# A change to a kernel

A Trainium2 kernel in Tile. Each change is traced through the code before it is run; then its result is given, and at the end why.

## The inputs

From the reference program:

~~~python
D_MODEL = 1024
BATCH = 1
SEQ = 1024
DEPTH = 2
DEC_BATCH = 1
DEC_SEQ = 32
PAST_LEN = 256
CHUNK = 64
N_MIXERS = 2
N_SGU_LAYERS = (DEPTH + 1) // 2
N_POOL_LAYERS = DEPTH // 2
D_SGU = 2 * D_MODEL
SGU_GROUPS = 8
SGU_GROUP_DIM = D_SGU // SGU_GROUPS
SGU_LEN = 128
POOL_WINDOWS = (2, 4, 8, 16)
POOL_GROUPS = len(POOL_WINDOWS)
POOL_GROUP_DIM = D_MODEL // POOL_GROUPS
POOL_MAX_W = max(POOL_WINDOWS)
POOL_STATE = POOL_MAX_W - 1
D_FF = 4 * D_MODEL
N_MOD = 6
EPS = 1e-6
kernel_name = "hybrid_sgu_pool_stream_encoder_step"
_drawn_inputs = setup_inputs
def setup_inputs(seed: int = 0) -> dict:
    key = jax.random.key(seed)
    ks = jax.random.split(key, 20)
    f32 = jnp.float32
    nrm = lambda k, shape, s=1.0: (jax.random.normal(k, shape, f32) * s)
    return {
        "x_prompt": nrm(ks[0], (BATCH, SEQ, D_MODEL)),
        "x_sample": nrm(ks[1], (DEC_BATCH, DEC_SEQ, D_MODEL)),
        "cache_pool": nrm(ks[2], (N_POOL_LAYERS, DEC_BATCH, POOL_STATE, D_MODEL)),
        "c_prompt": nrm(ks[3], (BATCH, D_MODEL)),
        "c_sample": nrm(ks[4], (DEC_BATCH, D_MODEL)),
        "g_norm": 1.0 + nrm(ks[5], (DEPTH, 4, D_MODEL), 0.05),
        "w_ada": nrm(ks[6], (DEPTH, D_MODEL, N_MOD * D_MODEL), 0.5 * D_MODEL ** -0.5),
        "b_ada": nrm(ks[7], (DEPTH, N_MOD * D_MODEL), 0.02),
        "sgu_w_in": nrm(ks[8], (N_SGU_LAYERS, D_MODEL, 2 * D_SGU), D_MODEL ** -0.5),
        "sgu_g_v": 1.0 + nrm(ks[9], (N_SGU_LAYERS, D_SGU), 0.05),
        "sgu_w_s": nrm(ks[10], (N_SGU_LAYERS, SGU_GROUPS, SGU_LEN, SGU_LEN), SGU_LEN ** -0.5),
        "sgu_b_s": 1.0 + nrm(ks[11], (N_SGU_LAYERS, SGU_GROUPS, SGU_LEN), 0.1),
        "sgu_w_out": nrm(ks[12], (N_SGU_LAYERS, D_SGU, D_MODEL), D_SGU ** -0.5),
        "pool_w_grp": nrm(ks[13], (N_POOL_LAYERS, POOL_GROUPS, POOL_GROUP_DIM, POOL_GROUP_DIM), POOL_GROUP_DIM ** -0.5),
        "pool_scale": 1.0 + nrm(ks[14], (N_POOL_LAYERS, D_MODEL), 0.1),
        "ffn_w_up": nrm(ks[15], (DEPTH, D_MODEL, D_FF), D_MODEL ** -0.5),
        "ffn_w_down": nrm(ks[16], (DEPTH, D_FF, D_MODEL), D_FF ** -0.5),
    }
def setup_inputs(seed=0):
    import zlib
    import numpy as np
    out = dict(_drawn_inputs(seed))
    spreads = {}
    factors = {}
    for name, (base, spread) in spreads.items():
        noise = np.random.default_rng([zlib.crc32(name.encode()), seed]).standard_normal(out[name].shape)
        drawn = base * np.exp(spread * noise) if base else spread * noise
        out[name] = __import__('jax').numpy.asarray(drawn.astype(out[name].dtype))
    for name, factor in factors.items():
        out[name] = (out[name] * factor).astype(out[name].dtype)
    return out
~~~

## The kernel

This version passes the check below. Parts that the changes do not touch are left out, as marked.

~~~python
from collections import deque
from contextlib import ExitStack
import concourse.bass as bass
import concourse.tile as tile
from concourse import mybir
from concourse.masks import make_identity
from concourse._compat import with_exitstack
F32 = mybir.dt.float32
F32R = mybir.dt.float32r
AF = mybir.ActivationFunctionType
ALU = mybir.AluOpType
AX = mybir.AxisListType
P = 128
D = 1024
KB = D // P
# ... lines 16 to 20 left out
HALO = 16
NV = 2
TILES = [(0, 384, 0), (384, 384, 0), (768, 256, DEC)]
NT = len(TILES)
# ... lines 25 to 39 left out
    b_ada,
    sgu_w_in,
    sgu_g_v,
    sgu_w_s,
    sgu_b_s,
    sgu_w_out,
    pool_w_grp,
    pool_scale,
    ffn_w_up,
    ffn_w_down,
    y_prompt,
    y_sample,
    state_pool_prompt,
    state_sgu_sample,
    state_pool_sample,
):
    nc = tc.nc
    act = nc.scalar.activation
    mm = nc.tensor.matmul
    time = {"pe": 0.0, "dve": 0.0}
    def tick(us):
        time["pe"] += us
        time["dve"] = max(time["dve"], time["pe"] - 4.0)
    def on_dve(op, fixed, rate):
        def run(out, *args, **kw):
            n = 1
            for k in out.shape[1:]:
                n *= k
            time["dve"] += fixed + n / rate
            return op(out, *args, **kw)
        return run
    tt = on_dve(nc.vector.tensor_tensor, 0.07, 950.0)
    stt = on_dve(nc.vector.scalar_tensor_tensor, 0.13, 950.0)
    ts = on_dve(nc.vector.tensor_scalar, 0.13, 1900.0)
    turn32 = on_dve(nc.vector.transpose, 0.06, 880.0)
    def pool(name, **kw):
        return ctx.enter_context(tc.tile_pool(name=name, bufs=1, reuse_waits="tile", **kw))
    const = pool("const")
    work = pool("work")
    psum = pool("psum", space=bass.MemoryType.PSUM)
    dram = pool("dram", space=bass.MemoryType.DRAM)
    ncol = [p + s for _, p, s in TILES]
    segs = [
        [(0, p, 0)] + ([(p, s, 1)] if s else []) for _, p, s in TILES
    ]
    hh = [None] * NT
    hl = [None] * NT
    def acc_tile(t):
        where = const if t < NT - 1 else work
        kw = {} if t < NT - 1 else {"tag": "acc", "bufs": 1}
        return where.tile([P, KB, HALO + ncol[t]], F32, name=f"acc{t}", **kw)
# ... lines 91 to 96 stand in the diff
    make_identity(nc, ident)
    onesr = const.tile([P, P], F32R, name="ones")
    ones = onesr.bitcast(F32)
    quad = const.tile([P, 32], F32, name="quad")
    nc.vector.tensor_reduce(
        out=quad, in_=ident.rearrange("p (c m) -> p m c", m=32), op=ALU.add, axis=AX.X
    )
    part = const.tile([P, 4, NV, 8], F32, name="part")
    inv = const.tile([P, 32], F32, name="inv")
    epsT = const.tile([P, 1], F32, name="eps")
    nc.vector.memset(epsT, EPS * D / P)
    for i in range(16):
        nc.vector.memset(inv[:, i : i + 1], 1.0 / (i + 1))
    def A(t, kb, c0=0, w=None):
        w = ncol[t] - c0 if w is None else w
        return acc[t][:, kb, HALO + c0 : HALO + c0 + w]
    def room(part, t, name, dtype=F32):
        return work.tile([P, KB, ncol[t]], dtype, tag=f"h{part}{t}", bufs=1, name=name)
    def ps_up(name):
        return psum.tile([P, 512], F32, tag="pu", bufs=2, name=name)
    def ps_dn(name):
        return psum.tile([P, 512], F32, tag="pd", bufs=3, name=name)
    def ps_ms(name):
        return psum.tile([P, 512], F32, tag="pm", bufs=3, name=name)
    def t_m(name):
        return work.tile([P, 384], F32, tag="m", bufs=3, name=name)
    def t_c(name):
        return work.tile([P, 384], F32, tag="c", bufs=3, name=name)
    def t_hid(kind, name, dtype=F32R):
        return work.tile([P, 384], dtype, tag="h" + kind, bufs=5, name=name)
    def t_st(name):
        return work.tile([P, 4], F32, tag="st", bufs=6, name=name)
    junk1 = t_st("junk")[:, 0:1]
    def t_x(name, shape):
        return work.tile(shape, F32, tag="x3", bufs=3, name=name)
    def t_raw(name):
        return work.tile([P, 1024], F32, tag="raw", bufs=RAW_SLOTS, name=name)
    one = t_hid("h", "one", F32)
    nc.vector.memset(one[:, :P], 1.0)
    nc.vector.tensor_copy(onesr, one[:, :P])
    rows = [
        [(g_norm.rearrange("l f (k p) -> (l f k) p", p=P), 64)],
        [(b_ada.rearrange("l (k p) -> (l k) p", p=P), 96)],
        [
            (c_prompt.rearrange("o (k p) -> (o k) p", p=P), 8),
            (c_sample.rearrange("o (k p) -> (o k) p", p=P), 8),
            (pool_scale.rearrange("o (k p) -> (o k) p", p=P), 8),
            (sgu_g_v.rearrange("o (k p) -> (o k) p", p=P), 16),
        ],
    ]
    vec_rows = [t_hid("l", f"row{i}", F32) for i in range(3)]
# ... lines 148 to 151 left out
    def load_vectors(queue, i, part):
        at = sum(k for _, k in rows[i][: part.start])
        for ap, k in rows[i][part]:
            queue.dma_start(vec_rows[i][at : at + k, :P], ap)
            at += k
    csil = const.tile([P, KB, NV], F32, name="csil")
    csil32 = work.tile([P, NV, 256], F32, tag="aa", bufs=2, name="csil32").rearrange(
        "p v (k m) -> p (v k) m", m=32
    )[:, 0:KB, :]
# ... lines 161 to 164 left out
        raw = vec_rows[2]
# ... lines 166 to 171 left out
        for raw, v in zip(vec_rows, vecs):
# ... lines 173 to 193 left out
    def add_ada(l, j):
        sl, q = j // 2, j % 2
        ada_last[(l, sl)] = len(stream)
        stream.append(
            (
                "ada",
# ... lines 200 to 206 left out
    ada_last = {}
    slots = deque(range(LENT - W_SLOTS, LENT))
    slots.rotate(LENT + 4)
    lent = {"left": LENT, "called": False}
    held = {}
# ... lines 212 to 225 left out
    def w_free(key):
        for i in held.pop(key):
            if i >= 0 and lent["called"]:
                lent["left"] -= 1
            else:
                slots.append(i)
    def w_call():
        lent["called"] = True
        for i in [i for i in slots if i >= 0]:
            slots.remove(i)
            lent["left"] -= 1
    def w_back():
        assert not lent["left"]
        lent.update(left=LENT, called=False)
        ring.clear()
        slots.extend(range(LENT))
    def add_wide(l, j):
        sl, q = j // 4, j % 4
        ada_last[(l, 2 * sl)] = ada_last[(l, 2 * sl + 1)] = len(stream)
# ... lines 245 to 254 left out
    def add_x(b):
        if b < 8:
            ap = x_prompt[0, b * P : (b + 1) * P, :]
        else:
            ap = x_sample[0]
        stream.append(("x", b, ap, None))
    def v_item(p, q):
        return (
            ("v", p, q),
            sgu_w_in[0][q * 256 : (q + 1) * 256, SGU + p * 512 : SGU + (p + 1) * 512].rearrange(
                "(k p) f -> p k f", p=P
            ),
            (2, 512),
        )
    def w_vpiece(p):
        for q in range(4):
            add_w(*v_item(p, q))
    def w_groups(n):
        gs, _ = mixes[n]
        for g in gs:
            for k in range(2):
                f = 2 * g + k
                add_w(
                    ("u", n, g, k),
                    sgu_w_in[0][:, f * P : (f + 1) * P].rearrange("(k p) f -> p k f", p=P),
                    (8, P),
                )
        for q in range(2):
            for g in gs:
                add_w(
                    ("o", n, g, q),
                    sgu_w_out[0][g * 256 : (g + 1) * 256, q * 512 : (q + 1) * 512].rearrange(
                        "(k p) d -> p k d", p=P
                    ),
                    (2, 512),
                )
    def w_upair(p):
        for j in range(4):
            f = 4 * p + j
            add_w(
                ("up", ("u", p), j),
                sgu_w_in[0][:, f * P : (f + 1) * P].rearrange("(k p) f -> p k f", p=P),
                (8, P),
                ("one", "two")[j % 2],
            )
        for q in range(4):
            add_w(
                ("dn", ("u", p), q),
                sgu_w_out[0][p * 512 : (p + 1) * 512, q * 256 : (q + 1) * 256].rearrange(
                    "(j p) d -> p j d", p=P
                ),
                (4, 256),
# ... lines 307 to 317 stand in the diff
                ("up", n, j),
                ffn_w_up[l][:, f * P : (f + 1) * P].rearrange("(k p) f -> p k f", p=P),
                (8, P),
                ("one", "two")[j % 2] if tiles == PAIR else "w",
            )
            if j % 2 == 1:
                one_ada()
        w = 256 // m
        for q in range(4 * m):
            add_w(
                ("dn", n, q),
                ffn_w_down[l][c * 512 : (c + m) * 512, q * w : (q + 1) * w].rearrange(
                    "(j p) d -> p j d", p=P
                ),
                (4 * m, w),
                "seven" if tiles == PAIR and (l, c) in SEVEN else "w",
            )
            one_ada()
    every = list(range(NT))
    PAIR = every[:2]
    passes = [(0, 0, [0], 1), (0, 0, [1], 1)]
    passes += [(0, c, PAIR, 1) for c in range(1, 8)]
    passes += [(0, c, [NT - 1], 2) for c in (0, 2, 4, 6)]
    passes += [(1, 0, [0], 1), (1, 0, [1], 1)]
    passes += [(1, c, PAIR, 1) for c in range(1, 8)]
# ... lines 343 to 349 stand in the diff
            add, l, j = rest.pop(0)
            add(l, j)
    for b in range(3):
        add_x(b)
    for q in range(4):
        for j in (8 + 2 * q, 9 + 2 * q, 2 * q, 2 * q + 1):
            add_ada(0, j)
        add_w(*v_item(0, q))
        if q == 0:
            for b in range(3, 6):
                add_x(b)
    first_ada = len(stream)
    for q in range(4):
        add_w(*v_item(1, q))
        if q < 3:
            add_x(6 + q)
    rest += [(add_ada, 0, j) for j in range(16, 40)] + [(add_wide, 0, j) for j in range(40, 48)]
    some_ada(8)
    for p in range(2, 4):
        w_vpiece(p)
        some_ada(8)
    rest += [(add_wide, 1, j) for j in (*range(8, 16), *range(8), *range(16, 48))]
    mixes = [((4, 5), every[:1]), ((6, 7), every[:1]), ((0, 1), every[2:]), ((2, 3), every[2:])]
    mixes += [((4, 5), every[1:]), ((6, 7), every[1:])]
    for n in range(len(mixes)):
        w_groups(n)
        if n == 1:
            for p in UPAIRS:
                w_upair(p)
                some_ada(3)
        if n > 3:
# ... lines 381 to 389 stand in the diff
    worder = [s[1] for s in stream if s[0] in ("w", "one", "two", "seven")]
    wpos = {k: i for i, k in enumerate(worder)}
    for _, key, _, _ in [s for s in stream if s[0] == "two"]:
        for x in ("A1", "A22", "S31", "S24"):
            wpos[("up", key[1], key[2] // 2, x)] = wpos[key]
    for _, key, _, _ in [s for s in stream if s[0] == "seven"]:
        for x in ("A1", "A22", "S31", "S24"):
            wpos[(*key, x)] = wpos[key]
    raws = {}
    loads = {}
    landed = {}
    LANDING = 5.0
    last_copy = [None]
    def behind_copy():
        return ExitStack() if last_copy[0] is None else tc.issue_after(last_copy[0])
    state = {"kept": 0, "issued": 0, "next": 0, "raw": 0, "used": 0, "folds": 0}
    deferred = []
    def in_raw(k):
        kind, key = stream[k][:2]
        return kind != "x" and not (kind == "ada" and k < first_ada)
    x_rows = [
        room("h", t, f"x_rows{t}")
        .rearrange("p k n -> p (k n)")
        .rearrange("p (b k n) -> p b k n", k=KB, n=P if t < NT - 1 else 32)
        for t in range(NT)
    ]
    junk = room("l", NT - 1, "xsq")
    def issue():
        while state["issued"] < len(stream):
            k = state["issued"]
            kind, key, ap, shape = stream[k]
            if in_raw(k):
                if state["raw"] == RAW_SLOTS:
                    return
                state["raw"] += 1
                r = t_raw(f"raw{k}")
            elif kind == "x":
                r = x_rows[min(key // 3, NT - 1)]
                r = r[:, key % 3] if key < 6 else r
            else:
                r = w_tile(f"raw{k}")
            if kind == "x" and key < 6:
                i = nc.sync.dma_start(r, ap.rearrange("t (k n) -> t k n", n=P))
            elif kind == "x":
                for j in range(ap.shape[0] // 32):
                    for a in range(4):
                        i = nc.sync.dma_start(
                            r[32 * a : 32 * a + 32, 4 * (key - 6) + j],
                            ap[32 * j : 32 * j + 32].rearrange("s (k a m) -> s a k m", a=4, m=32)[:, a],
                        )
            else:
                i = nc.sync.dma_start(r.rearrange("p (a b) -> p a b", a=shape[0]), ap)
# ... lines 442 to 444 left out
            state["issued"] += 1
# ... lines 446 to 458 left out
    def quads(n, j, r1, r2):
# ... lines 460 to 463 left out
        def second():
# ... lines 465 to 467 left out
            for at, x in ((512, a21), (0, a11)):
                w = slice(at, at + 512)
# ... lines 470 to 472 left out
        def third():
# ... lines 474 to 476 left out
            state["raw"] -= 1
        def fourth():
            w_split(key("A22"), a22, 512)
            state["raw"] -= 1
        subs.extend([(2, first), (2, second), (2, third), (1, fourth)])
    def sevens(key, r):
# ... lines 483 to 502 left out
        def fourth():
            parts("A22", a22, 256)
            state["raw"] -= 1
# ... lines 506 to 533 left out
        slot = {1: (0, 0), 2: (1, 1), 4: (2, 2), 5: (3, 3)}.get(which)
# ... lines 535 to 546 left out
    def do_ada_pe(l, sl, q, r):
        if q == 0:
            ada_acc[0] = ps_ms(f"ada{l}_{sl}")
# ... lines 550 to 581 left out
                work.tile([P, 512], F32, tag="aa", bufs=2, name=f"aa{l}_{sl}_{w}_{i}")
# ... lines 583 to 585 left out
        aa = ada_acc[0]
# ... lines 587 to 599 left out
    def turn_sums(l, sl, r, w, aa):
        ns = w // 256
        i = sl * ns % 4
        if i == 0 and state["folds"]:
# ... lines 604 to 616 left out
        state["folds"] = 1
        def fold():
            state["folds"] = 0
            pa = ps_ms(f"ada{l}_{sl}")
# ... lines 621 to 634 left out
    def defer(step, us=None):
        at = 0.0 if us is None else max(time["pe"], time["dve"]) + us
        deferred.append((at, step))
    def run_deferred(force=False):
        n = len(deferred)
        while n > 0 and (force or deferred[0][0] <= time["pe"]):
# ... lines 641 to 644 left out
    def x_turn(b, r):
        t = b // 3
        c0 = (b - 3 * t) * P
        for half in range(2):
# ... lines 649 to 652 left out
            dst = acc[t][:, half * 4 : half * 4 + 4, HALO + c0 : HALO + c0 + P]
# ... lines 654 to 667 left out
    def stream_ready():
        k = state["next"]
        if k >= len(stream):
            return False
        if subs:
            return len(slots) - state["kept"] >= subs[0][0]
        return len(slots) - state["kept"] >= {"w": 2, "one": 2, "two": 2, "seven": 1}.get(stream[k][0], 0)
    def stream_step():
        if not subs and stream[state["next"]][0] == "one":
            issue()
            state["next"] += 1
        k = state["next"]
# ... lines 680 to 682 left out
        if kind in ("two", "seven"):
# ... lines 684 to 688 left out
            if not subs:
                state["next"] += 1
# ... lines 691 to 704 left out
        elif kind == "ada":
# ... lines 706 to 712 left out
        state["next"] += 1
        if in_raw(k):
            state["raw"] -= 1
        issue()
    def stream_waits():
        kind, key = stream[state["next"]][:2]
        main = kind in ("w", "one", "two", "seven")
        near = main and wpos[key] <= state["used"] + 2
        if last_copy[0] is not None and not near and time["pe"] < landed.get(state["next"], 1e9):
            return True
        if main:
            return bool(fillers) and wpos[key] > state["used"] + 5 and time["dve"] > time["pe"] + 1.0
        return kind in ("ada", "wide") and time["dve"] > time["pe"] + 0.5
    def need_w(key):
        state["used"] = max(state["used"], wpos[key])
        while key not in witem:
# ... lines 729 to 731 left out
    def need_ada(l, which):
        k = max(ada_last[(l, which * 4 + i)] for i in range(4))
        while state["next"] <= k:
# ... lines 735 to 743 left out
    def pull(force=False):
# ... lines 745 to 751 left out
        else:
            f = next((f for f in list(fillers)[:2] if open_(f)), None)
            if f is None:
                return False
        try:
            step = next(f[1])
# ... lines 758 to 765 left out
    def weave(streams=1):
        if streams:
            n = 0
            run_deferred()
            while n < streams and stream_ready() and not stream_waits():
                turn = bool(subs) and stream[state["next"]][0] == "wide"
                stream_step()
                n += not turn
        while time["dve"] < time["pe"] - slack[0] and fillers:
            if not pull():
                break
    def finish(tag):
        while any(f[0] == tag for f in fillers):
# ... lines 779 to 801 left out
    class Stat:
        def __init__(self, t, tag, split=True, small=False):
            self.t, self.tag, self.n, self.split, self.small = t, tag, ncol[t], split, small
            self.todo = []
        def square_small(self, k, src):
# ... lines 807 to 817 left out
            if k + w == KB:
# ... lines 819 to 822 left out
        def add_small(self):
            while self.todo:
# ... lines 825 to 834 left out
        def square(self, k, src=None):
# ... lines 836 to 865 left out
            if k + w == KB and self.split:
# ... lines 867 to 887 left out
    def residual(st, l, cf, tag, out, store=True, stat=True, loads=None, r=None, small=False):
        t = st.t
        n = ncol[t]
        xos = {}
        def load(k2):
            xos[k2] = t_x(f"xo_{tag}_{k2}", [P, 2, n])
            i = nc.sync.dma_start(xos[k2], xd[t][:, 2 * k2 : 2 * k2 + 2, :])
            if loads is not None:
                loads.append(i.ins)
        if r is None:
            got = []
            yield from st.finish(got)
            r = got[0]
        st2 = Stat(t, tag + "x", small=small)
        for half in range(2):
            for k2 in (2 * half, 2 * half + 1):
                load(k2)
            for k2 in (2 * half, 2 * half + 1):
# ... lines 906 to 917 left out
                a = acc[t][:, 2 * k2 : 2 * k2 + 2, HALO:]
# ... lines 919 to 922 left out
        if store:
            nc.sync.dma_start(xd[t], acc[t][:, :, HALO:])
        out.append(st2)
    def modulate(st, l, cf, sh, keep=False):
        t = st.t
        got = []
        yield from st.finish(got)
        yield from apply(t, l, cf, sh, got[0])
    def apply(t, l, cf, sh, r, keep=False):
        hh[t] = room("h", t, f"hh{l}_{cf}_{t}", F32R)
        hl[t] = room("l", t, f"hl{l}_{cf}_{t}", F32R)
        parts = [[(k, *seg) for seg in segs[t]] for k in range(KB)]
        if keep and len(segs[t]) == 1:
            parts = [parts[k] + parts[k + 1] for k in range(0, KB, 2)]
        for part in parts:
            xs = []
            for k, c0, w, v in part:
                x = A(t, k, c0, w)
                a = t_m(f"mt{t}_{k}_{v}")[:, :w] if keep else x
                stt(
                    out=a,
                    in0=x,
                    scalar=coef[:, l, cf, v, k : k + 1],
                    in1=r[:, c0 : c0 + w],
                    op0=ALU.mult,
                    op1=ALU.mult,
                )
                xs.append(a)
            if keep:
                yield False
            for i, (a, (k, c0, w, v)) in enumerate(zip(xs, part)):
                if keep and i > 0:
                    yield False
                b = mod[:, l, sh * 8 + k, v : v + 1]
                act(out=hh[t][:, k, c0 : c0 + w], in_=a, func=AF.Identity, bias=b, scale=1.0)
            for a, (k, c0, w, v) in zip(xs, part):
                stt(
                    out=hl[t][:, k, c0 : c0 + w],
                    in0=a,
                    scalar=mod[:, l, sh * 8 + k, v : v + 1],
                    in1=hh[t][:, k, c0 : c0 + w].bitcast(F32),
                    op0=ALU.add,
                    op1=ALU.subtract,
                )
            yield False
    def first_norm(t):
        n = ncol[t]
        nb = 3
        cp = t_c(f"r_h0_{t}")
        got = []
        yield from spread(t, ssx[:, 3 * t : 3 * t + nb], f"h0_{t}", got, cp)
        act(out=cp[:, :n], in_=got[0][:, :n], func=AF.Copy)
        yield "statistics"
        yield from apply(t, 0, 0, 0, cp, keep=True)
    def last_first_norm(t):
        for j in range(ncol[t] // 32):
            turn32(acc[t][:, :, HALO + 32 * j : HALO + 32 * j + 32], x_rows[t][:, j])
        yield False
        st = Stat(t, f"h0_{t}")
        for k in range(KB):
            st.square(k)
        yield False
        got = []
        yield from st.finish(got)
        yield "statistics"
        yield from apply(t, 0, 0, 0, got[0], keep=True)
    def products(ps, n, terms, of=None):
# ... lines 990 to 996 left out
    def v_mm(ps, p, b, ks):
# ... lines 998 to 1001 left out
        for k in ks:
            wh, wl = need_w(("v", p, k // 2))
            o = (k % 2) * 512
            if b == 8:
# ... lines 1006 to 1008 left out
                mm(ps[: 2 * m, :], a, wl[:, o : o + 512], start=False, stop=k == KB - 1)
# ... lines 1010 to 1014 left out
            a_l = hl[t][:, k, c0 : c0 + m]
            mm(ps[:m, :], a_h, wh[:, o : o + 512], start=k == 0, stop=False)
            mm(ps[:m, :], a_h, wl[:, o : o + 512], start=False, stop=False)
            mm(ps[:m, :], a_l, wh[:, o : o + 512], start=False, stop=k == KB - 1)
# ... lines 1019 to 1029 left out
    def statistics(h):
        while next(h) != "statistics":
            pass
    def stream_to(kind, key):
        k = max(i for i, s in enumerate(stream) if s[0] == kind and s[1] == key)
        while state["next"] <= k:
# ... lines 1036 to 1040 left out
    def early_mm(bs, q):
        wh, wl = witem[("v", 0, q)]
        for second in (False, True):
            for k, b in [(k, b) for k in range(2) for b in bs] if q == 0 else [
                (k, b) for b in bs for k in range(2)
            ]:
# ... lines 1047 to 1049 left out
                a_h, a_l = hh[t][:, kb, c0 : c0 + P], hl[t][:, kb, c0 : c0 + P]
                w = slice(k * 512, k * 512 + 512)
                for a in (a_h,) if second else (a_h, a_l):
                    mm(
# ... lines 1054 to 1057 left out
                        stop=kb == KB - 1 and second,
# ... lines 1059 to 1062 left out
    def conditions(q):
        stream_to("ada", (0, 4 + q, 1))
        stream_to("ada", (0, q, 1))
# ... lines 1066 to 1071 left out
    def row(h):
        next(h)
        next(h)
    with tc.manual_schedule():
# ... lines 1076 to 1085 left out
        next(h0)
        next(h0)
        stream_to("ada", (0, 4, 0))
        turn_vectors()
        stream_to("ada", (0, 4, 1))
        next(h0)
        statistics(h0)
        fold()
        next(h0)
        stream_to("ada", (0, 0, 1))
        fold()
        stream_to("w", ("v", 0, 0))
        next(h0)
        late_hi.pop()()
        next(h0)
# ... lines 1101 to 1103 left out
        next(h1)
        turn()
        next(h1)
        stream_to("ada", (0, 5, 1))
        turn()
        fold()
        next(h1)
# ... lines 1111 to 1113 left out
        next(h1)
        row(h1)
        stream_to("ada", (0, 1, 1))
        next(h0)
# ... lines 1118 to 1120 left out
        for q in range(1, 4):
# ... lines 1122 to 1124 left out
            next(h1)
# ... lines 1126 to 1129 left out
            if q < 3:
                conditions(q + 1)
                fold()
                next(h0)
# ... lines 1134 to 1139 left out
        v_mm(ps, 0, 5, range(KB))
# ... lines 1141 to 1155 left out
        for _ in range(3):
# ... lines 1157 to 1160 left out
    def last_normed():
        next(h2)
        yield
        next(h2)
# ... lines 1165 to 1167 left out
        for _ in h2:
            pass
        yield
        for half in range(2):
# ... lines 1172 to 1175 left out
            nc.vector.tensor_copy(x[:, :, 0:DEC], hh[NT - 1][:, ks, 256 : 256 + DEC])
            nc.vector.tensor_copy(x[:, :, DEC:], hl[NT - 1][:, ks, 256 : 256 + DEC])
            hs.append(x)
    HK = KB // 2
    combo = {}
    u_open = []
    def u_sums():
        while lent["left"] or "acc" not in u_open:
# ... lines 1184 to 1186 left out
        x = work.tile([P, 3, 2, 384], F32R, tag="acc", bufs=1, name="combo_acc")
        units += [(x[:, i, 0], x[:, i, 1]) for i in range(3)]
        def both(t, k):
            return hh[t][:, k, :].bitcast(F32), hl[t][:, k, :].bitcast(F32)
# ... lines 1191 to 1195 left out
        combo[1] = [(hh[0][:, k], hl[0][:, k]) for k in range(HK)]
        for k in range(HK):
            while k == HK - 1 and "hs" not in u_open:
# ... lines 1199 to 1218 left out
        while "h0" not in u_open:
# ... lines 1220 to 1232 left out
    for p, b in v_order:
        ps = ps_dn(f"pv{p}_{b}")
        v_mm(ps, p, b, range(KB))
        v_end(ps, p, b)
        next(h2_steps, None)
        if p == 2 and b < NT:
            with tc.issue_after(loads[("v", 2, 3)]):
                nc.sync.dma_start(xd[b], acc[b][:, :, HALO:])
        if p == 2 and b == NT - 1:
            u_open.append("acc")
# ... lines 1243 to 1265 left out
    fillers.append(("state", sgu_state()))
    fold_lag[0] = 0.3
    pending = []
    def flush():
        while pending:
# ... lines 1271 to 1274 left out
    def accumulate(t, d, ps, first):
        n = ncol[t]
# ... lines 1277 to 1280 left out
    def up_terms(wkey, t):
        wh, wl = need_w(wkey)
        return [
            (wh[:, k * P : (k + 1) * P], wl[:, k * P : (k + 1) * P], hh[t][:, k, :], hl[t][:, k, :])
            for k in range(KB)
# ... lines 1286 to 1301 left out
    def gating(t, mix, put):
        n = ncol[t]
# ... lines 1304 to 1317 left out
        def factors(g):
            wt, _, turn = mix[g]
            while turn:
# ... lines 1321 to 1376 left out
    def sgu_item(p, t, mix, after):
        gs, tiles = mixes[p]
        last = t == tiles[-1]
        n = ncol[t]
# ... lines 1381 to 1399 left out
        def down():
            for d in range(KB):
# ... lines 1402 to 1419 left out
        for j in range(4):
# ... lines 1421 to 1423 left out
            weave(2 if len(tiles) == 1 else 1)
# ... lines 1425 to 1430 left out
    def take_hid(name, many):
        if not many:
            more_hid[:] = [None, 0]
        else:
            i = more_hid[1]
            more_hid[1] += 1
            if i % 10 >= 5:
                if more_hid[0] is None:
                    assert not lent["left"]
# ... lines 1440 to 1442 left out
    def ffn_item(p, t, after):
        l, c, tiles, m = passes[p]
        last = t == tiles[-1]
        n = ncol[t]
# ... lines 1447 to 1458 left out
        def down():
            for d in range(KB):
# ... lines 1461 to 1469 left out
                if d == 0 and after is not None:
                    st = Stat(t, f"rf{l}_{t}", l == 0 or t < NT - 1)
                if after is not None:
                    st.square(d)
                    if l == 1 and t == NT - 1:
# ... lines 1475 to 1485 left out
        for j in range(4 * m):
            up(j)
            weave()
            if j == 0:
                flush()
                if far_hid:
                    far_hid.clear()
                    acc[NT - 1] = acc_tile(NT - 1)
                if tiles == [1] and c == 0:
                    singles.append(l)
                    fillers.appendleft(("combos", combos()))
                if l == 1 and c + m == 8 and last and t == NT - 1:
# ... lines 1498 to 1502 left out
    def pair_item(p, after, ends, gate=None):
        l, c, tiles, _ = passes[p] if gate is None else ("u", p[1], PAIR, 1)
        n = ncol[0]
        hid = {t: [None] * 4 for t in tiles}
        seven = gate is None and (l, c) in SEVEN
        blocks = {x: [] for x in ("B11", "B21", "B22", "T1", "T2", "T3", "T4")}
        raw = {}
# ... lines 1510 to 1524 left out
                    work.tile([P, 512], F32R, tag="aa", bufs=2, name=f"fa{j}{name}")[:, :n] for j in range(2)
# ... lines 1526 to 1577 left out
        def parts(x):
# ... lines 1579 to 1581 left out
            return [(hh[t][:, k0 + k, :], hl[t][:, k0 + k, :]) for k in range(HK)]
        def quad_product(ps, jp, w, x, first):
            key, at = w
            wh, wl = need_w(("up", p, jp, key))
            tick(12 * (0.004 + n / 2265.0))
            for k, (rh, rl) in enumerate(parts(x)):
                o = slice(at + k * P, at + (k + 1) * P)
# ... lines 1589 to 1601 left out
        def up(jp):
# ... lines 1603 to 1614 left out
            if jp == 0:
                flush()
                finish("combos" if gate is None else "usums")
                if state["kept"]:
                    state["kept"] = 0
# ... lines 1620 to 1624 left out
            while late_puts:
# ... lines 1626 to 1661 left out
        def down():
            sts = {}
            for q in range(4):
                wh, wl = need_w(("dn", p, q))
                for t in tiles:
                    two = [(d, ps_dn(f"pg{l}_{c}_{t}_{d}")) for d in (2 * q, 2 * q + 1)]
                    wait = (3 if gate is None else 2) if q == 0 and t == tiles[-1] else 4
# ... lines 1669 to 1671 left out
                    for d, ps in two:
# ... lines 1673 to 1679 left out
                        if d % 2 == 1 and t == tiles[-1]:
# ... lines 1681 to 1684 left out
        def down_seven():
            banks = {}
            PLAN = {
# ... lines 1688 to 1700 left out
            def product(q, i, js=(0, 1)):
                x, w, at, b = PLAN[i]
# ... lines 1703 to 1706 left out
                for jp in js:
                    rh, rl = blocks[b][jp]
                    o = slice(at + jp * P * (1 if w == "A22" else 2), at + jp * P * (1 if w == "A22" else 2) + P)
# ... lines 1710 to 1763 left out
            def squares(t):
                st = Stat(t, f"rf{l}_{t}")
                for d in range(KB):
# ... lines 1767 to 1775 left out
        if seven and not far_hid:
            finish(f"ffn{l}_{NT - 1}")
            x = work.tile([P, 3, 2, 384], F32R, tag="acc", bufs=1, name="far")
# ... lines 1779 to 1785 left out
        if passes[p + 1][2] != PAIR:
            slack[0] = 0.0
            finish(f"ffn{l}_{NT - 1}")
            fillers.append(late_norm.pop())
# ... lines 1790 to 1796 left out
        for i, (c0, r0, nr) in enumerate(LAST):
            for r in range(r0, r0 + nr, 32):
                nc.sync.dma_start(
                    last_ps["raw"][r : r + 32, i].rearrange("p (j m) -> p j m", m=32),
                    xtd[:, :, :, c0 + r : c0 + r + 32].rearrange("s a k m -> s (a k) m"),
                )
    def turn_x(i):
        if i == 0:
            last_ps["x"] = rows_last("h", "xlast")
        _, r0, nr = LAST[i]
        turn32(
            last_ps["x"][r0 : r0 + nr, i].rearrange("p (k a s) -> p a k s", k=KB, a=4),
            last_ps["raw"][r0 : r0 + nr, i].rearrange("p (a k m) -> p a k m", a=4, k=KB),
        )
    def scale_last(d):
        t = NT - 1
        for c0, w, v in segs[t]:
            a = A(t, d, c0, w)
            act(out=a, in_=a, func=AF.Copy, scale=coef[:, 1, 3, v, d : d + 1])
    def turn_last(d):
        half = d // 4
        for i, (c0, _, _) in enumerate(LAST):
            if d % 4 == 0:
                take = ps_up if half == 0 and i < 2 else (ps_ms if half == 0 or i < 2 else ps_dn)
                last_ps[(i, half)] = take(f"yT{i}_{half}")
            nc.tensor.transpose(
                last_ps[(i, half)][:, (d % 4) * P : (d % 4 + 1) * P], A(NT - 1, d, c0, P), ident
            )
    def mix_to_ffn(st, l):
        t = st.t
        out = []
        need_ada(l, 2)
        last = t == NT - 1
        r = []
        if l == 0 and last:
            yield from st.finish(r)
            while not combined:
                yield 1.0
        yield from residual(
            st,
            l,
            1,
            f"r1_{l}_{t}",
            out,
            store=l == 0 or not last,
            r=r[0] if r else None,
            small=last,
        )
        if l == 1 and last:
            for a in range(4):
                nc.sync.dma_start(xtd[:, a], acc[t][32 * a : 32 * a + 32, :, HALO:])
        need_ada(l, 4)
# ... lines 1849 to 1857 stand in the diff
                    stt(
                        out=a,
                        in0=a,
                        scalar=coef[:, l, 2, v, k : k + 1],
                        in1=got[0][:, c0 : c0 + w],
                        op0=ALU.mult,
# ... lines 1864 to 1877 stand in the diff
                b = mod[:, l, 3 * 8 + k, v : v + 1]
                act(out=h, in_=a.bitcast(F32), func=AF.Identity, bias=b, scale=1.0)
                stt(out=a, in0=a.bitcast(F32), scalar=b, in1=h.bitcast(F32), op0=ALU.add, op1=ALU.subtract)
            yield False
    late_norm = []
    singles = []
    combined = []
    def both(t, k):
        return hh[t][:, k : k + 2, :].bitcast(F32), hl[t][:, k : k + 2, :].bitcast(F32)
    def t_two(name):
        return t_x(name, [P, 768]).rearrange("p (k n) -> p k n", k=2)
    def keep_parts(x, out):
        for i, (h, l) in enumerate(out):
            act(out=h, in_=x[:, i, :], func=AF.Copy)
            tt(out=l, in0=x[:, i, :], in1=h.bitcast(F32), op=ALU.subtract)
    def combos():
        while lent["left"] or not singles:
            yield 1.0
        singles.clear()
        units = []
        for tag, n in (("R", 8), ("hh2", 3), ("hl2", 3)):
            x = work.tile([P, n, 2, 384], F32R, tag=tag, bufs=1, name=f"combo_{tag}")
            units += [(x[:, i, 0], x[:, i, 1]) for i in range(n)]
        spare_hid[:] = [units.pop(0) for _ in range(2)]
        for i in (2, 3, 4):
            combo[i] = units[4 * i - 8 : 4 * i - 4]
        combo[1] = [(hh[0][:, k], hl[0][:, k]) for k in range(HK)]
        for k in (0, 2):
            x, y, z = (t_two(f"combo_{v}{k}") for v in "xyz")
            tt(out=x, in0=both(0, k)[0], in1=both(0, k)[1], op=ALU.add)
            tt(out=y, in0=both(0, HK + k)[0], in1=both(0, HK + k)[1], op=ALU.add)
            yield True
            tt(out=z, in0=y, in1=x, op=ALU.subtract)
            keep_parts(z, combo[3][k : k + 2])
            yield True
            tt(out=z, in0=both(1, k)[0], in1=both(1, k)[1], op=ALU.add)
            tt(out=x, in0=x, in1=z, op=ALU.subtract)
            keep_parts(x, combo[1][k : k + 2])
            yield True
            tt(out=y, in0=y, in1=x, op=ALU.subtract)
            keep_parts(y, combo[2][k : k + 2])
            yield True
            tt(out=z, in0=both(1, HK + k)[0], in1=both(1, HK + k)[1], op=ALU.add)
            tt(out=z, in0=z, in1=y, op=ALU.subtract)
            keep_parts(z, combo[4][k : k + 2])
            yield False
        combined.append(1)
    def to_ffn0(st):
        fillers.append((f"ffn0_{st.t}", mix_to_ffn(st, 0)))
    def upair_item(p):
        gs = (2 * p, 2 * p + 1)
# ... lines 1929 to 1955 left out
    def upairs():
        u_open.append("h0")
        need_w(("up", ("u", UPAIRS[0]), 0, "A1"))
        state["kept"] = 2
# ... lines 1960 to 1965 left out
        acc[NT - 1] = acc_tile(NT - 1)
    for p, (gs, tiles) in enumerate(mixes):
# ... lines 1968 to 1970 left out
        for t in tiles:
# ... lines 1972 to 1974 left out
    late = pool("late")
    pool_ext = {}
    def to_pool(st):
        t = st.t
        n = ncol[t]
        npr, nsm = TILES[t][1], TILES[t][2]
        def run():
# ... lines 1982 to 1984 left out
            small = t == NT - 1
            if small:
                yield from st.finish(r)
                while len(combined) < 2:
# ... lines 1989 to 1991 left out
            got = []
            yield from out[0].finish(got)
            r = got[0]
            if nsm:
                ext = t_m("ext")
                pool_ext["e"] = ext.rearrange("p (k c) -> p k c", k=KB)
# ... lines 1998 to 2012 left out
            for k in range(KB):
# ... lines 2014 to 2032 left out
            if t == 0:
                nc.vector.memset(acc[0][:, :, 0:HALO], 0.0)
            if t + 1 < NT:
                nc.vector.tensor_copy(acc[t + 1][:, :, 0:HALO], acc[t][:, :, n : n + HALO])
            yield 0.5 if t == NT - 1 else False
            if t == NT - 1:
                for src, out_ap, nm in (
                    (acc[t][:, :, HALO + npr - 32 : HALO + npr], state_pool_prompt[0, 0], "p"),
                    (pool_ext["e"][:, :, 16:48], state_pool_sample[0, 0], "s"),
                ):
                    so = t_x(f"stp_{nm}", [P, 256]).rearrange("p (k s) -> p k s", k=KB)
                    turn32(so, src)
                    for a in range(4):
                        nc.sync.dma_start(
                            out_ap.rearrange("t (k a s) -> a t k s", k=KB, a=4)[a],
# ... lines 2048 to 2050 left out
            parts = [(acc[t][:, :, 0 : HALO + npr], npr, 0, "p")]
            if nsm:
                parts.append((pool_ext["e"], nsm, npr, "s"))
            for src, w, dst0, nm in parts:
                for g in range(4):
# ... lines 2056 to 2058 left out
                    for lev in range(g + 1):
                        nxt = t_x(f"win{t}{nm}{g}_{lev}", [P, 2, HALO + w])
                        lo += step
                        tt(
                            out=nxt[:, :, lo:],
                            in0=cur[:, :, lo:],
                            in1=cur[:, :, lo - step : HALO + w - step],
# ... lines 2066 to 2070 left out
                    body = cur[:, :, HALO:]
                    hsrc = src[:, 2 * g : 2 * g + 2, HALO:]
                    dst = acc[t][:, 2 * g : 2 * g + 2, HALO + dst0 : HALO + dst0 + w]
                    win = WINDOWS[g]
                    first = t == 0
                    if first:
                        tt(
                            out=cur[:, :, HALO : HALO + win],
                            in0=cur[:, :, HALO : HALO + win],
# ... lines 2080 to 2082 left out
                        tt(
                            out=dst[:, :, 0:win],
                            in0=cur[:, :, HALO : HALO + win],
# ... lines 2086 to 2104 left out
                    wgs[g] = late.tile([P, 2, 256], F32, tag="wg", bufs=1, name=f"wg{t}_{g}")
# ... lines 2106 to 2130 left out
    def run_ffn(l, after):
        for p, (pl, c, tiles, m) in enumerate(passes):
            if pl != l:
                continue
            ends = [t for t in tiles if not any(q[0] == l and t in q[2] for q in passes[p + 1 :])]
            if tiles == PAIR:
                pair_item(p, after, ends)
                continue
            for t in tiles:
                if c == 0:
                    if any(f[0] == f"ffn{l}_{t}" for f in fillers) and not far_hid:
                        flush()
                    finish(f"ffn{l}_{t}")
# ... lines 2144 to 2146 left out
    def turn_out(t):
        y_sq[t] = room("hl"[t], 1, f"y_sq{t}").rearrange("p k n -> p (k n)")
        for i in range(TILES[t][1] // 32):
            turn32(
                y_sq[t][:, 256 * i : 256 * i + 256].rearrange("p (k s) -> p k s", k=KB),
                acc[t][:, :, HALO + 32 * i : HALO + 32 * i + 32],
            )
            yield i % 2 == 0
    def store_out(t, queue, ks):
        col0, npr, _ = TILES[t]
        y = y_prompt[0, col0 : col0 + npr, :].rearrange("(i m) c -> m i c", m=32)
        for k in ks:
            for a in range(4):
                x = y_sq[t][32 * a : 32 * a + 32].rearrange("p (i k s) -> p i k s", k=KB, s=32)
# ... lines 2161 to 2163 left out
    def to_out(st):
# ... lines 2165 to 2169 left out
        if nsm:
            blocks.append((npr, nsm, y_sample[0]))
        def last():
            turn_last(KB - 2)
            pn = ps_dn("pn_last")
            nb = len(LAST)
            for k in (0, KB - 1):
                if k > 0:
                    turn_last(KB - 1)
                for i, (c0, _, _) in enumerate(LAST):
                    mm(
                        pn[:, 2 * i : 2 * i + 2],
                        st.sq[:, k, c0 : c0 + P],
                        ones[:, 0:2],
                        start=k == 0 and i == 0,
                        stop=k > 0 and i == nb - 1,
                        skip_group_check=True,
                    )
            sums = pn[:, : 2 * nb].rearrange("p (b c) -> p b c", c=2)[:, :, 0]
            r, q = (t_st(f"{x}_last")[:, :nb] for x in ("r", "q"))
            act(out=r, in_=sums, func=AF.Abs_reciprocal_sqrt, scale=1.0 / D)
            tt(out=q, in0=r, in1=r, op=ALU.mult)
            stt(out=q, in0=sums, scalar=-0.5 / D, in1=q, op0=ALU.mult, op1=ALU.mult)
            stt(out=r, in0=q, scalar=1.5, in1=r, op0=ALU.add, op1=ALU.mult)
            xt = last_ps["x"]
            dsts = [dst for _, _, dst in blocks]
            for i, (_, r0, nr) in enumerate(LAST):
                rows = slice(r0, r0 + nr)
                for half in range(2):
                    d = slice(half * 512, half * 512 + 512)
                    y, x = last_ps[(i, half)][rows, :], xt[rows, i, d]
                    if nr == P:
                        stt(out=x, in0=y, scalar=r[rows, i : i + 1], in1=x, op0=ALU.mult, op1=ALU.add)
                        nc.sync.dma_start(dsts[i][:, d], x)
                        continue
                    z = t_x(f"zlast{half}", [P, 512])[rows, :]
                    if half == 0:
                        act(out=z, in_=y, func=AF.Copy, scale=r[rows, i : i + 1])
                        nc.gpsimd.tensor_tensor(out=x, in0=z, in1=x, op=ALU.add)
                    else:
                        w = slice(0, 320)
                        act(out=z[:, w], in_=y[:, w], func=AF.Copy, scale=r[rows, i : i + 1])
                        nc.gpsimd.tensor_tensor(out=x[:, w], in0=z[:, w], in1=x[:, w], op=ALU.add)
                        w = slice(320, 512)
                        stt(
                            out=x[:, w],
                            in0=y[:, w],
                            scalar=r[rows, i : i + 1],
                            in1=x[:, w],
                            op0=ALU.mult,
                            op1=ALU.add,
                        )
# ... lines 2222 to 2227 stand in the diff
                return
            loads = []
            yield from residual(st, 1, 3, f"r2_1_{t}", [], store=False, stat=False, loads=loads)
            if t == 1:
                yield from store_out(0, nc.sync, range(4, KB))
            yield from turn_out(t)
            if t == 0:
                yield from store_out(0, nc.gpsimd, range(4))
            else:
                yield from store_out(1, nc.sync, range(6))
                yield from store_out(1, nc.gpsimd, range(6, KB))
        fillers.append((f"out_{t}", run()))
    run_ffn(1, to_out)
    flush()
    for t in PAIR:
        finish(f"squares_{t}")
    for t in range(NT):
        finish(f"out_{t}")
_INS = [
    "x_prompt", "x_sample", "cache_pool", "c_prompt", "c_sample", "g_norm", "w_ada", "b_ada",
    "sgu_w_in", "sgu_g_v", "sgu_w_s", "sgu_b_s", "sgu_w_out", "pool_w_grp", "pool_scale",
    "ffn_w_up", "ffn_w_down",
]
_OUTS = [
    ((1, SEQ, D), "float32"),
    ((1, DEC, D), "float32"),
    ((1, 1, 15, D), "float32"),
    ((1, 1, DEC, SGU), "float32"),
    ((1, 1, 15, D), "float32"),
]
def kernel(**inputs):
    import numpy as _np
    import concourse.bacc as _bacc
    import concourse.tile as _tile
    from concourse import mybir as _mybir
    from concourse.bass_utils import run_bass_kernel_spmd as _run
    nc = _bacc.Bacc(
        "TRN2", target_bir_lowering=False, num_devices=1, dynamic_dma_scratch_size=1024
    )
    arrays, args = {}, []
    for name in _INS:
        a = _np.ascontiguousarray(inputs[name])
        arrays[f"in_{name}_dram"] = a
        args.append(
            nc.dram_tensor(
                f"in_{name}_dram", a.shape, _mybir.dt.from_np(a.dtype), kind="ExternalInput"
            ).ap()
        )
    for i, (shape, dtype) in enumerate(_OUTS):
        dt = _mybir.dt.from_np(_np.dtype(dtype))
        args.append(nc.dram_tensor(f"out_{i}_dram", shape, dt, kind="ExternalOutput").ap())
# ... lines 2279 to 2282 left out
~~~

## The check

Each version is built for the chip and then run in the instruction-level simulator with its race detector on. The run must end, and the outputs must be finite and agree with the reference within bounds. A version can fail by a data race, a semaphore race, a deadlock, NaN or inf, wrong values, a read of memory that it has not written, or a refusal by the build. The simulator fills memory that was never written with NaN and refuses most reads of bytes that still belong to an earlier tile. Tile gives a tile its slot at its first write; tiles of one tag take their slots in the order in which the code first writes them, while other ready work may be reordered; a deadlock over slots is found when the kernel is built.

## Change 1, to the kernel above

~~~diff
--- before.py
+++ after.py
@@ -91,6 +91,7 @@
     acc = [acc_tile(t) for t in range(NT)]
     xd = [dram.tile([P, KB, n], F32, name=f"xd{t}") for t, n in enumerate(ncol)]
     vd = dram.tile([SEQ + DEC, SGU], F32, name="vd")
+    scaled = dram.tile([P, KB, ncol[-1]], F32, name="scaled")
     LAST = [(0, 0, P), (P, 0, P), (ncol[-1] - P, P - DEC, DEC)]
     xtd = dram.tile([32, 4, KB, ncol[-1]], F32, name="xtd")
     ident = const.tile([P, P], F32, name="ident")
@@ -307,11 +308,11 @@
             )
     def w_chunk(n, ada=0):
         l, c, tiles, m = passes[n]
-        left = [ada]
+        at = [0]
         def one_ada():
-            if left[0] > 0:
-                left[0] -= 1
-                some_ada(1)
+            i, calls = at[0], 6 * m
+            at[0] += 1
+            some_ada((i + 1) * ada // calls - i * ada // calls)
         for j in range(4 * m):
             f = 4 * c + j
             add_w(
@@ -343,7 +344,7 @@
     passes += [(1, c, [NT - 1], 2) for c in (0, 2, 4, 6)]
     LEND_AT = (("v", 1, 3), ("up", 0, 0))
     UPAIRS = (0, 1)
-    SEVEN = ((1, 4), (1, 5), (1, 6), (1, 7))
+    SEVEN = ((0, 5), (0, 6), (1, 4), (1, 5), (1, 6), (1, 7))
     rest = []
     def some_ada(n):
         for _ in range(min(n, len(rest))):
@@ -381,9 +382,9 @@
             some_ada(5)
     for n, (l, c, tiles, m) in enumerate(passes):
         if tiles == PAIR:
-            w_chunk(n, (1 if c < 3 else 2) if l else (5 if c == 1 else 6) if c < 7 else 1)
+            w_chunk(n, 0 if l else {1: 5, 2: 6, 3: 8, 4: 8, 5: 0, 6: 0, 7: 5}[c])
             continue
-        w_chunk(n)
+        w_chunk(n, 8 if l and c == 0 and tiles == [NT - 1] else 0)
         if l == 0 and tiles != [NT - 1] and c > 0:
             some_ada(c + 1 if tiles == [1] else 2)
     some_ada(99)
@@ -1849,9 +1850,6 @@
         if last:
             got = []
             yield from out[0].finish(got)
-            if l == 0:
-                late_norm.append((f"ffn{l}_{t}", apply(t, l, 2, 3, got[0])))
-                return
             for k in range(KB):
                 for c0, w, v in segs[t]:
                     a = A(t, k, c0, w)
@@ -1864,14 +1862,14 @@
                         op1=ALU.mult,
                     )
                 yield False
-            nc.sync.dma_start(xd[t], acc[t][:, :, HALO:])
+            nc.sync.dma_start(scaled, acc[t][:, :, HALO:])
             late_norm.append((f"ffn{l}_{t}", shift(t, l)))
             return
         yield from modulate(out[0], l, 2, 3)
     def shift(t, l):
         hh[t] = room("h", t, f"hh{l}_2_{t}", F32R)
         hl[t] = room("l", t, f"hl{l}_2_{t}", F32R)
-        nc.sync.dma_start(hl[t].bitcast(F32), xd[t])
+        nc.sync.dma_start(hl[t].bitcast(F32), scaled)
         for k in range(KB):
             for c0, w, v in segs[t]:
                 a, h = hl[t][:, k, c0 : c0 + w], hh[t][:, k, c0 : c0 + w]
@@ -2222,6 +2220,8 @@
                     nc.sync.dma_start(dsts[i][:, d], x)
             yield False
         def run():
+            while state["next"] <= max(ada_last[(1, 20 + i)] for i in range(4)):
+                yield 1.0
             need_ada(1, 5)
             if t == NT - 1:
                 yield from last()
~~~

### Trace

1. The hunks in order.
- Hunk 1 adds the DRAM tile `scaled`, [P, 8, 288] F32.
- Hunk 2 makes `one_ada` spread `ada` items over `6 * m` calls. It sets stream order only.
- Hunk 3 adds (0,5) and (0,6) to `SEVEN`, which touches stream kinds, the far tile on tag "acc" and the `fa` tiles on tag "aa".
- Hunk 4 gives new per-pass counts of wide items.
- Hunk 5 lets layer 0's last tile take the scale-then-`shift` path.
- Hunk 6 moves the store and load from `xd[t]` to `scaled`.
- Hunk 7 makes `run()` of `to_out` yield until the last adaptive items are streamed.

2. `scaled`: who writes it before the read? `nc.sync.dma_start(scaled, acc[t][:, :, HALO:])` has shape [P, 8, 288] on both sides. The load in `shift` goes into `hl[t].bitcast(F32)`, also [P, 8, 288]. `late_norm.append` comes after the store in the same generator, so the load is traced later, and Tile orders the pair through the DRAM tile. Layer 1 overwrites it after layer 0's load, and that is a tracked dependency as well.

3. Does layer 0 still have its residual? `store=l == 0 or not last` is true, so `residual` writes the unscaled value to `xd[2]`. The `to_pool` residual reads `xd[t]` back. With the old target the scaled value would have overwritten it; the new name keeps it. The removed `apply` also scaled `acc` in place, so the arithmetic is scale, then `act` with the bias, then `stt` for the low part, as before. Operands are SBUF F32 or F32R on ScalarE and VectorE. This closes.

4. Is `acc[2]` free when the far tile takes tag "acc", bufs=1? At (0,5), `if seven and not far_hid:` first runs `finish(f"ffn{l}_{NT - 1}")`. The generator then ends after its store into `scaled`. `while not combined` is satisfied, because `combos` finishes at `jp == 0` of the first pair pass. The far tile needs 3·2·384·4 = 9216 bytes; `acc` has 8·304·4 = 9728, so no growth.

5. When does `acc[2]` come back? The first `ffn_item` after (0,7) is (0,0,[2],2). At `j == 0` it runs `flush()`, then `far_hid.clear()` and `acc[NT - 1] = acc_tile(NT - 1)`. `to_pool` of tile 1 writes `acc[t + 1][:, :, 0:HALO]`. Could that happen before the new tile? Its filler is appended near the end of pass 7's down and has to pass statistics and a residual first. The printed lines put the new tile directly after `flush()`. A too-early copy looks improbable, though lines 1982 to 2032 are partly left out.

6. Hunk 2 by hand. With m = 1 there are two calls in the up loop and four in the down loop, 6 in all. For ada = 8 the differences of 0, 1, 2, 4, 5, 6, 8 give 1, 1, 2, 1, 1, 2. For ada = 5 they are 0, 1, 1, 1, 1, 1. For ada = 0 all are zero. The sum is exactly `ada`, and the old cap of 6 is gone.

7. Where do the wide items fall? `rest` first holds 24 plain items and 8 wide ones. Three `some_ada(8)` calls take the 24 plain ones. Then 48 wide ones join, making 56. Group n = 1 takes 3 + 3 and n = 4, 5 take 5 + 5, so 16 are placed. Layer 0's single-tile passes at c = 0 take none. Pair passes 1 to 4 take 5 + 6 + 8 + 8 = 27, which brings the total to 43. Passes 5 and 6 take 0. Pass 7 takes 5, total 48. The last 8 go to (1,0,[2]), total 56.

8. Is 43 a boundary between sums? `sl, q = j // 4, j % 4` makes groups of four, and every range in `rest` starts at a multiple of four. 43 = 10·4 + 3, so the eleventh group has q = 0, 1, 2 ahead of pass 5's weights. In layer 1's order (8..15, 0..7, 16..47), these are wide items 40, 41, 42, that is j = 32, 33, 34. Item j = 35 (q = 3) stands in pass 7 after its second up weight, by the 0, 1 of step 6.

9. What does an open group hold? The wide path makes `work.tile([P, 512], F32, tag="aa", bufs=2, name=f"aa{l}_{sl}_{w}_{i}")`, indexed by `i`, and then uses `aa = ada_acc[0]`. The name carries `sl` and not `q`, and the variable outlives one item, so the sums are carried from q = 0 until q = 3 hands them to `turn_sums`. Two conditions (`NV = 2`) suggest one tile for each, both slots of the tag. The range of `i` is on a left-out line.

10. Who else takes "aa"? `pair_item` has `work.tile([P, 512], F32R, tag="aa", bufs=2, name=f"fa{j}{name}")[:, :n] for j in range(2)`, which is two tiles, both slots. Its condition is left out, but it can hardly serve every pair pass, as passes 1 to 4 interleave wide items with their blocks. The `seven` passes with `blocks` T1 to T4 need the extra storage. Layer 0's passes 5 and 6 are now such passes.

11. Was this combination aligned before? Old layer 0 took 5 + 6·5 + 1 = 36 of 40. Old layer 1 took 1 + 1 + 2 = 4 by c = 3. All 56 were placed, 14 whole groups, before (1,4), the first seven pass. So the old order never had an open sum beside `fa` tiles. The two zeros in the new dictionary keep new items out of passes 5 and 6, but do not finish the group begun in pass 4.

12. Follow pass 5. Its weights come after item 42 in the stream, so `need_w` has processed q = 2 by then. The next wide item is behind all of pass 5 and pass 6's weights and two of pass 7's. Pass 5 first writes an `fa` tile, and both slots are needed. One at least still belongs to the open sum, whose remaining accesses (q = 3 and the turn) are issued later. Under `tc.manual_schedule()` the engine's order is the traced one. In that order a write waiting for the slot holds back the later accesses that would release it. Could the stream run ahead to q = 3? It needs weight slots for passes 5, 6 and part of 7, which come back only as those passes are used. So no.

13. A second place of the same kind: pass 7's first wide item may be streamed before pass 6's down is flushed, while pass 6's `fa` tiles are live. Whether a guard exists is on left-out lines 680 to 712.

14. Hunk 7: `ada_last[(1, 20 + i)]` covers j = 40..47, placed in (1,0,[2]). Tile 0 and 1 output fillers yield until those pass, and later `need_w` calls advance the stream. By the final `finish` all weights are used, so this wait ends. `need_ada(1, 4)` needs j up to 39, item 47, in pass 7 of layer 0, before layer 1.

15. Weighing. Data flow through `scaled`, the residual in `xd` and the return of `acc` hold on the printed lines. The fault met first is the open adaptive sum at 43 items across seven passes that want both "aa" slots, a slot cycle found at build. Finite wrong values would need the slot to be handed over, which Tile does not do. What stays uncertain is the left-out condition around the `fa` tiles. The forecast is a deadlock.

Verdict before the run: it deadlocks (chance of passing: 27 in 100).

### Result

The version deadlocked.

~~~text
DeadlockException: Deadlock detected!
Tile wg0_3_12737 (needed by I-12738, InstDMACopy from kernel.py::2104) is waiting for a slot of tag 'wg' of pool 'late' (bufs=1); all of that tag's slots are held by wg0_1_12493.
Tile hl0_2_2_11208 (needed by I-11209, InstDMACopy from kernel.py::1872) is waiting for a slot of tag 'hl2' of pool 'work' (bufs=1); all of that tag's slots are held by combo_hl2_6893.
Tile fa00_5_T1_1_9916 (needed by I-9918, InstActivation from kernel.py::1274) is waiting for a slot of tag 'aa' of pool 'work' (bufs=2); all of that tag's slots are held by aa1_8_512_0_9410, aa1_8_512_1_9411.
Tile raw229_10018 (needed by I-10019, InstDMACopy from kernel.py::442) is waiting for a slot of tag 'raw' of pool 'work' (bufs=3); all of that tag's slots are held by raw226_9769, raw227_9867, raw228_9969.
If the tiles on a line above must be live at the same time, raise bufs= for their tag or give some of them another tag.
  line 2279, in kernel: with _tile.TileContext(nc) as tc:
~~~

## Trying a fix

Steps 8 to 12 found it: `fa00_5_T1_1_9916` of pass (0,5) needs tag `aa`, whose 2 slots `aa1_8_512_0_9410` and `aa1_8_512_1_9411` hold, the group cut after 43 items. Whole groups must end before pass 5; step 13's neighbour, wide items close behind a seven pass, likely needs distance too.

~~~diff
--- before.py
+++ after.py
@@ -383,7 +383,7 @@
     for n, (l, c, tiles, m) in enumerate(passes):
         if tiles == PAIR:
-            w_chunk(n, 0 if l else {1: 5, 2: 6, 3: 8, 4: 8, 5: 0, 6: 0, 7: 5}[c])
+            w_chunk(n, 0 if l or c > 4 else 8)
             continue
-        w_chunk(n, 8 if l and c == 0 and tiles == [NT - 1] else 0)
+        w_chunk(n, 8 if l and c == 2 and tiles == [NT - 1] else 0)
         if l == 0 and tiles != [NT - 1] and c > 0:
             some_ada(c + 1 if tiles == [1] else 2)
~~~

The 16 earlier items and 4 times 8 make 48, twelve whole groups before pass 5; the last 8 complete 56. They now stand in (1,2,[2]), a whole chunk behind pass (1,7), so its `fa` tiles should be gone. The output fillers yield longer, yet no printed `finish` asks for them before the end. Left over are denser items in passes 1 and 2 and the layer 0 path with `scaled` and the far tile. Chance of passing: 70 in 100.

The patched version passed the check.

The pass confirms that 48 items, twelve whole groups, ahead of pass 5 end the deadlock; the patched version was not run on a chip. The patch cures the fault. It gives up the change's 5 items in pass 7 and its place for the last 8. The move to `c == 2` and the emptied pass 7 guard against step 13's case, a guess at left-out lines.

## Why change 1 failed

A tile keeps its slot until its last traced access, which is how Tile releases tiles. With 2 slots in the tag, both held by the sums, a carried group of four whose remaining items wait behind another pass's weights therefore has to be finished, its turn included, before that pass fills the same tag with tiles of its own. The earlier kernel kept to this: its first seven pass was (1,4), and all 56 items, 14 whole groups, were placed by (1,3).

On a chip. The build stops while the instructions are being ordered, so no program exists and nothing reaches a chip.

The trace in hindsight. Steps 8 to 12 decided it. The message confirms what step 9 guessed, two tiles for the open sum, and the `fa` tiles in pass 5 of step 10. Two details are false or unsupported. Steps 8 and 12 put j = 35 after two of pass 7's up weights; `one_ada()` is called at `j % 2 == 1`, so with `ada` 5 its first call (j = 1) places 0 and its second (j = 3) places 1, and the item stands after the fourth up weight. Step 12 also places pass 5 under `tc.manual_schedule()`, but the printed block closes before `def last_normed()`, and no printed line puts the pair passes inside such a block. Neither changes the forecast. The item is still behind all of pass 5's and pass 6's weights, and they share tag 'raw' with it, whose tiles are first written in the order of the code even where other ready work may be reordered.

Step 13's second place is not a fault shown by any run: the failing version stopped at pass 5, and the patched version keeps wide items away from both places, so its pass does not show that they had to move. Step 5's doubt about `acc` is settled for the simulator by that pass. The waits on 'raw', 'hl2' and 'wg' were not forecast by name; they are gone with the wait on 'aa', though no line was mended for them.

To carry over. When streamed items carry sums in a tag that other passes also fill, add up the items that are processed before each such pass first writes the tag, and check that the total is a whole number of groups.
